# A change to a kernel

A Trainium2 kernel in raw Bass. Each change is traced through the code before it is run; then its result is given, and at the end why.

## The inputs

From the reference program:

~~~python
D_MODEL = 1024
BATCH = 1
SEQ = 512
DEPTH = 1
MEM_LEN = 256
MLA_HEADS = 8
MLA_NOPE_DIM = 64
MLA_ROPE_DIM = 32
MLA_V_DIM = 64
MLA_Q_LORA = 384
MLA_KV_LORA = 256
FOX_HEADS = 8
FOX_HEAD_DIM = 64
MEM_HEADS = 4
MEM_HEAD_DIM = 128
N_BRANCHES = 3
D_FF = 2816
BLOCK_Q = 128
ROPE_THETA = 10000.0
LN_EPS = 1e-5
RMS_EPS = 1e-6
DEEPNORM_ALPHA = (2.0 * DEPTH) ** 0.25
DEEPNORM_BETA = (8.0 * DEPTH) ** -0.25
MLA_W = MLA_HEADS * MLA_V_DIM
FOX_W = FOX_HEADS * FOX_HEAD_DIM
MEM_W = MEM_HEADS * MEM_HEAD_DIM
IN_COLS = MLA_Q_LORA + MLA_KV_LORA + MLA_ROPE_DIM + 3 * FOX_W + FOX_HEADS + MEM_W + N_BRANCHES * D_MODEL
kernel_name = "hybrid_mla_fox_memxattn_macaron_deepnorm"
_drawn_inputs = setup_inputs
def setup_inputs(seed: int = 0) -> dict:
    key = jax.random.key(seed)
    ks = jax.random.split(key, 32)
    L = DEPTH
    def nrm(k, shape, scale):
        return jax.random.normal(k, shape, jnp.float32) * scale
    x = nrm(ks[0], (BATCH, SEQ, D_MODEL), 1.0)
    mem = nrm(ks[1], (BATCH, MEM_LEN, D_MODEL), 1.0)
    start = jax.random.randint(ks[2], (BATCH, 1), 0, 1024, dtype=jnp.int32)
    positions = (start + jnp.arange(SEQ, dtype=jnp.int32)[None, :]).astype(jnp.int32)
    return {
        "x": x,
        "mem": mem,
        "positions": positions,
        "ln1_g": 1.0 + nrm(ks[3], (L, D_MODEL), 0.02),
        "ln1_b": nrm(ks[4], (L, D_MODEL), 0.02),
        "ffn1_w_in": nrm(ks[5], (L, D_MODEL, 2 * D_FF), D_MODEL ** -0.5),
        "ffn1_w_down": nrm(ks[6], (L, D_FF, D_MODEL), D_FF ** -0.5 * DEEPNORM_BETA),
        "w_in": nrm(ks[7], (L, D_MODEL, IN_COLS), D_MODEL ** -0.5),
        "b_gate": nrm(ks[8], (L, N_BRANCHES * D_MODEL), 0.01),
        "mla_q_norm": 1.0 + nrm(ks[9], (L, MLA_Q_LORA), 0.02),
        "mla_w_uq": nrm(ks[10], (L, MLA_Q_LORA, MLA_HEADS * (MLA_NOPE_DIM + MLA_ROPE_DIM)), MLA_Q_LORA ** -0.5),
        "mla_kv_norm": 1.0 + nrm(ks[11], (L, MLA_KV_LORA), 0.02),
        "mla_w_ukv": nrm(ks[12], (L, MLA_KV_LORA, MLA_HEADS * (MLA_NOPE_DIM + MLA_V_DIM)), MLA_KV_LORA ** -0.5),
        "fox_b_f": 2.0 + nrm(ks[13], (L, FOX_HEADS), 0.5),
        "mem_w_kv": nrm(ks[14], (L, D_MODEL, 2 * MEM_W), D_MODEL ** -0.5),
        "w_br_mla": nrm(ks[15], (L, MLA_W, D_MODEL), MLA_W ** -0.5),
        "w_br_fox": nrm(ks[16], (L, FOX_W, D_MODEL), FOX_W ** -0.5),
        "w_br_mem": nrm(ks[17], (L, MEM_W, D_MODEL), MEM_W ** -0.5),
        "w_out": nrm(ks[18], (L, D_MODEL, D_MODEL), D_MODEL ** -0.5 * DEEPNORM_BETA),
        "ln2_g": 1.0 + nrm(ks[19], (L, D_MODEL), 0.02),
        "ln2_b": nrm(ks[20], (L, D_MODEL), 0.02),
        "ffn2_w_in": nrm(ks[21], (L, D_MODEL, 2 * D_FF), D_MODEL ** -0.5),
        "ffn2_w_down": nrm(ks[22], (L, D_FF, D_MODEL), D_FF ** -0.5 * DEEPNORM_BETA),
        "ln3_g": 1.0 + nrm(ks[23], (L, D_MODEL), 0.02),
        "ln3_b": nrm(ks[24], (L, D_MODEL), 0.02),
    }
def setup_inputs(seed=0):
    import zlib
    import numpy as np
    out = dict(_drawn_inputs(seed))
    spreads = {}
    factors = {'ln1_g': 2.942,
     'b_gate': 34.779,
     'mla_q_norm': 8.0,
     'mla_kv_norm': 8.0,
     'fox_b_f': 3.046,
     'ln2_g': 2.806,
     'ln2_b': 2.919,
     'ln3_g': 8.443,
     'ln3_b': 8.278}
    for name, (base, spread) in spreads.items():
        noise = np.random.default_rng([zlib.crc32(name.encode()), seed]).standard_normal(out[name].shape)
        drawn = base * np.exp(spread * noise) if base else spread * noise
        out[name] = __import__('jax').numpy.asarray(drawn.astype(out[name].dtype))
    for name, factor in factors.items():
        out[name] = (out[name] * factor).astype(out[name].dtype)
    return out
~~~

## The kernel

This version passes the check below. Parts that the changes do not touch are left out, as marked.

~~~python
from contextlib import ExitStack
import numpy as np
import concourse.bass as bass
from concourse import mybir
F32 = mybir.dt.float32
F32R = mybir.dt.float32r
I32 = mybir.dt.int32
ALU = mybir.AluOpType
ACT = mybir.ActivationFunctionType
AX = mybir.AxisListType
P = 128
S, D, M = 512, 1024, 256
KD = D // P
NT = S // P
FF = 2816
NF = FF // P
HEADS, MEM_HEADS = 8, 4
NOPE, ROPE, DV = 64, 32, 64
QK_MLA = NOPE + ROPE
QL, KVL = 384, 256
KQ, KKV = QL // P, KVL // P
FOX_W = 512
ALPHA = 2.0 ** 0.25
# ... lines 24 to 33 left out
RING = 4
# ... lines 35 to 37 left out
B_MV = B_MK + 4
B_C = B_MV + 4
B_KF = B_C + KQ + KKV
# ... lines 41 to 46 left out
B_MG = B_FV2 + 2
# ... lines 48 to 50 left out
B_END = B_DN2 + NF
E_MK, E_MV, E_C, E_KF, E_MQ, E_FQK, E_UQ, E_K, E_V, E_FV, E_ALL = 0, 4, 6, 11, 13, 17, 25, 33, 41, 45, 49
J_MEM, J_MLA, J_FOX, J_END = 0, 4, 12, 20
# ... lines 54 to 56 left out
def shape_constants():
    c = np.zeros((P, 8), np.float32)
    half = ROPE // 2
# ... lines 60 to 68 left out
def layer_program(nc, x, mem, positions, ln1_g, ln1_b, ffn1_w_in, ffn1_w_down, w_in, b_gate,
                  mla_q_norm, mla_w_uq, mla_kv_norm, mla_w_ukv, fox_b_f, mem_w_kv, w_br_mla, w_br_fox,
                  w_br_mem, w_out, ln2_g, ln2_b, ffn2_w_in, ffn2_w_down, ln3_g, ln3_b, consts, out):
    with ExitStack() as ctx:
# ... lines 73 to 87 left out
        X = at("X", [P, NT, D], F32, 80 * K1)
        merged = at("merged", [P, KD, S], F32, 80 * K1)
        A = 96 * K1
# ... lines 91 to 93 left out
        Q = at("Q", [P, HEADS, S], F32, A)
        craw = at("craw", [P, KQ + KKV, S], F32, A)
# ... lines 96 to 98 left out
        cqhi = at("cqhi", [P, KQ, S], F32R, A + 20 * K1)
        cqlo = at("cqlo", [P, KQ, S], F32R, A + 26 * K1)
        V = at("V", [P, NT, 512], F32, A + 32 * K1)
        mv = at("mv", [P, 2, 512], F32, A + 32 * K1)
        rms = at("rms", [P, 2, S], F32, A + 36 * K1)
# ... lines 104 to 107 left out
        ckhi = at("ckhi", [P, KKV, S], F32R, A + 56 * K1)
        cklo = at("cklo", [P, KKV, S], F32R, A + 60 * K1)
# ... lines 110 to 116 left out
        T = PB + 5 * K1
        pthi = at("pthi", [P, 1024], F32R, T)
        ptlo = at("ptlo", [P, 1024], F32R, T + 4 * K1)
        res = at("res", [P, 2, D], F32, T)
        tabs = at("tabs", [P, 5, S], F32, 80 * K1)
        rtmp = at("rtmp", [P, S], F32, 90 * K1)
        G = T + 8 * K1
# ... lines 124 to 128 left out
        lng = at("lng", [P, D], F32, G)
        lnb = at("lnb", [P, D], F32, G + 4 * K1)
# ... lines 131 to 139 left out
        SM = Z + 3584
# ... lines 141 to 143 left out
        gq, bf = rms_gain[:, 0:KQ + KKV], rms_gain[:, 5:6]
        moments = at("moments", [P, 16], F32, SM + 160)
        stats = moments[:, 0:12].rearrange("p (a b) -> p a b", b=6)
        mvar, rstd = moments[:, 12:14], moments[:, 14:16]
# ... lines 148 to 151 left out
        ps = ctx.enter_context(nc.psum_tensor("ps", [P, 8, 512], F32))
        spill = nc.dram_tensor("spill_x1", (S, D), F32, kind="Internal").ap()
        def sem(name):
            return ctx.enter_context(nc.semaphore(name))
        w_raw = [sem(f"w_raw{i}") for i in range(RING)]
        w_hi, w_lo = sem("w_hi"), sem("w_lo")
        w_used = sem("w_used")
# ... lines 159 to 163 left out
        sp_out = sem("sp_out")
        f_rows = sem("f_rows")
        y_out = sem("y_out")
        pool_c = sem("pool_c")
        act_c = sem("act_c")
        t_done = sem("t_done")
        t_hi, t_lo = sem("t_hi"), sem("t_lo")
# ... lines 171 to 176 stand in the diff
        pj = sem("pj")
        sq_done, ss_done = sem("sq_done"), sem("ss_done")
        rm_sd, rm_r = sem("rm_sd"), sem("rm_r")
        cn, cn_hi, cn_lo = sem("cn"), sem("cn_hi"), sem("cn_lo")
        tb_v, tb_s = sem("tb_v"), sem("tb_s")
        fg_v, fg_s = sem("fg_v"), sem("fg_s")
        rp = sem("rp")
# ... lines 184 to 196 left out
        def wait(eng, s, v):
            if not isinstance(v, int) or v > 0:
                eng.wait_ge(s, v)
        def apart(eng, *held):
            if any(not isinstance(v, int) for v in held):
# ... lines 202 to 223 left out
        def before(br, i, p):
# ... lines 225 to 229 left out
            n, like, _ = block(B_MG + 16 * br + 2 * p - 2, i)
# ... lines 231 to 238 left out
        def _(sp):
            def load(b, src):
                n, like, lap = b
                apart(sp, n)
                wait(sp, w_lo, n - RING + 1)
# ... lines 244 to 246 left out
                sp.dma_start(dst, src).then_inc(w_raw[like % RING], 16)
# ... lines 248 to 269 left out
            sp.dma_start(cst[:], consts).then_inc(c_in, 16)
            first = up(B_UP1, ffn1_w_in)
            for t in range(2):
                sp.dma_start(X[:, t, :], xv[t]).then_inc(x_in[t], 16)
            load(block(B_UP1), kcols(ffn1_w_in, 0))
            for t in range(2, NT):
                sp.dma_start(X[:, t, :], xv[t]).then_inc(x_in[t], 16)
# ... lines 277 to 279 left out
            sp.dma_start(res[:, :, :], memv).then_inc(m_in, 16)
            with nc.allow_non_contiguous_dma(reason="small per-feature parameters"):
                sp.dma_start(bg[:], b_gate.rearrange("(c p) -> p c", p=P)).then_inc(k_in, 16)
                sp.dma_start(gq[:, 0:KQ], mla_q_norm.rearrange("(c p) -> p c", p=P)).then_inc(k_in, 16)
                sp.dma_start(gq[:, KQ:KQ + KKV], mla_kv_norm.rearrange("(c p) -> p c", p=P)).then_inc(k_in, 16)
                sp.dma_start(bf[0:HEADS, :], fox_b_f.rearrange("(p a) -> p a", a=1)).then_inc(k_in, 16)
            sp.dma_start(pos[64:96, :], positions.partition_broadcast(ROPE)).then_inc(k_in, 16)
# ... lines 287 to 299 left out
            for t in range(NT):
                wait(sp, lnc, 6 * (t + 1))
                sp.dma_start(spill[t * P:(t + 1) * P, :], X[:, t, :]).then_inc(sp_out, 16)
# ... lines 303 to 306 left out
            n, like, lap = block(B_KF)
            wait(sp, w_lo, n - RING + 1)
            kfv = raw[:, n % RING, :].rearrange("p (k m) -> p k m", m=P)
            sp.dma_start(kfv[:, :, 64:96], kcols(w_in, C_KPE, ROPE)).then_inc(w_raw[n % RING], 16)
            with nc.allow_non_contiguous_dma(reason="eight columns"):
                sp.dma_start(kfv[:, :, 96:104], kcols(w_in, C_FLOG, HEADS)).then_inc(kf_in, 16)
# ... lines 313 to 325 left out
            wait(sp, fg_v, 7)
            wait(sp, rp, 12)
            for r0, s0 in ((64, 1), (65, 2), (66, 0), (67, 0), (96, 0), (97, 0), (98, 3), (99, 4)):
                sp.dma_start(Kt[r0:r0 + 1, :, :], tabs[0:HEADS, s0, :]).then_inc(f_rows, 16)
            for b, (w_br, gate) in enumerate(((w_br_mem, 2), (w_br_mla, 0), (w_br_fox, 1))):
# ... lines 331 to 335 left out
            wait(sp, ms_lo, KD)
            wait(sp, sp_out, 16 * NT)
            for t in range(NT):
                sp.dma_start(X[:, t, :], spill[t * P:(t + 1) * P, :]).then_inc(x_in[t], 16)
# ... lines 340 to 345 left out
            wait(sp, lnc, 6 * 2 * NT)
            ln_params(ln3_g, ln3_b)
            with sp.Fori(2, NF // 2) as i:
                second(i)
            dn2 = down(B_DN2, ffn2_w_down)
            with sp.Fori(0, NF // 4) as i:
# ... lines 352 to 361 stand in the diff
            nc.gpsimd.memset(maskF[:], 0.0).then_inc(pool_c, 1)
            nc.gpsimd.memset(ones[:], 1.0).then_inc(pool_c, 1)
            pool.wait_ge(pool_c, 3)
            nc.gpsimd.affine_select(out=ident[:], in_=ident[:], compare_op=ALU.not_equal, fill=1.0, base=0,
                                    pattern=[[-1, P]], channel_multiplier=1).then_inc(pool_c, 1)
            nc.gpsimd.affine_select(out=maskF[:], in_=maskF[:], compare_op=ALU.is_ge, fill=NEG, base=0,
                                    pattern=[[-1, P]], channel_multiplier=1).then_inc(pool_c, 1)
            def low(b):
                n, like, lap = b
                v = wcols(like)
                pool.wait_ge(w_hi, n + 1)
                nc.gpsimd.tensor_tensor(v(wlo), v(raw), v(whi).bitcast(F32), ALU.subtract).then_inc(w_lo, 1)
# ... lines 374 to 381 left out
                for j in range(RING):
                    low(block(B_MG + 3 + j, i))
            for n in range(B_MG + 47, B_OUT + 3):
                low(block(n))
            with pool.Fori(0, (B_END - B_OUT - 3) // RING) as i:
                for j in range(RING):
# ... lines 388 to 393 stand in the diff
                n, like, lap = b
                v = wcols(like)
                act.wait_ge(w_raw[like % RING], lap * 16 + 16)
                if like == B_KF:
                    act.wait_ge(kf_in, 16)
                wait(act, w_used, n - RING + 1)
# ... lines 400 to 405 left out
            def sd(q):
                act.wait_ge(lnc, 6 * q + 3)
                nc.scalar.activation(rstd[:, q % 2:q % 2 + 1], mvar[:, 1:2], ACT.Sqrt,
                                     bias=cst[:, 2:3]).then_inc(ln_sd, 1)
            def up(b0, h0):
                def body(i):
                    for p in range(2):
                        na, la, _ = block(b0 + 2 * p, i)
                        f = i * 2 + p
                        act.wait_ge(w_used, na + 1)
                        wait(act, h_done, f + h0 - 1)
# ... lines 417 to 420 left out
            def hidden_hi(f, slot, h0, after=None):
                apart(act, f)
                act.wait_ge(h_done, f + h0 + 1)
                if after is not None:
                    act.wait_ge(w_used, after)
                nc.scalar.activation(hhi[:, slot, :], row(h, f), ACT.Copy).then_inc(hs_hi, 1)
            def ffn(b0, b1, h0, start):
# ... lines 428 to 433 left out
                with act.Fori(0, 4) as i:
                    for j in range(RING):
                        n, _, _ = block(b1 + j, i)
# ... lines 437 to 441 left out
            def evac(dst, src, done_sem, done, **kw):
                act.wait_ge(done_sem, done)
                nc.scalar.activation(dst, src, ACT.Identity if kw else ACT.Copy, **kw).then_inc(ev, 1)
# ... lines 445 to 539 left out
            def head(kind, J, hd, pair, p, more, nxt, a, b, after=lambda qt: None):
                j = J(0)
                src = v_source(kind, hd)
                apart(act, j)
                wait(act, pv_done, j)
                nc.scalar.activation(v_parts(kind)[0], src, ACT.Copy).then_inc(sv_hi, 1)
                def probs_hi(kb):
                    w = S if kind == "mem" else S - P * kb
                    off = PT_OFF[kind != "mem"][kb]
                    act.wait_ge(pt_done, pt_first(j) + kb + 1)
                    nc.scalar.activation(pthi[:, off:off + w], ps[:, 2 + kb % 2, 0:w],
                                         ACT.Copy).then_inc(ph_done, 1)
                probs_hi(0)
                probs_hi(1)
                after(-1)
                for qt in range(NT):
                    if qt >= 2 and kind != "mem":
                        probs_hi(qt)
                    if more:
                        exponentials(kind, J(1), 1 - p, qt)
                    after(qt)
                if nxt is not None:
                    stage(*nxt)
                a()
                apart(act, j)
                act.wait_ge(pv_done, j + 1)
                if kind == "mem":
                    nc.scalar.activation(MQ[:, hd, :], ps[:, 4 + p, :], ACT.Copy).then_inc(o_done, 1)
                else:
                    t = Q if kind == "mla" else FQK
                    nc.scalar.activation(rows(t, 64 * p, 64 * p + 64, pair), ps[64:128, 4 + p, :],
                                         ACT.Copy).then_inc(oc_done, 1)
                b()
            memory_query(0)
            stage("mem", 0, 0, 0, 0)
            for c, width in enumerate((QL, KVL)):
                act.wait_ge(ss_done, c + 1)
                nc.scalar.activation(rms[:, c, :], ps[:, 2 + c, :], ACT.Sqrt, scale=1.0 / width,
                                     bias=cst[:, 3:4]).then_inc(rm_sd, 1)
# ... lines 579 to 586 left out
            for hd in range(MEM_HEADS):
                n = B_FQK + 2 * hd
                def fill_a():
                    evac(FQK[:, 2 * hd, :], ps[:, 6, :], w_used, n + 1)
                    high(block(n + 4))
                def fill_b():
                    evac(FQK[:, 2 * hd + 1, :], ps[:, 7, :], w_used, n + 2)
                    high(block(n + 5))
                    if hd in (1, 2):
                        for c in (range(KQ) if hd == 1 else range(KQ, KQ + KKV)):
                            act.wait_ge(cn, c + 1)
                            dst = cqhi[:, c, :] if c < KQ else ckhi[:, c - KQ, :]
                            nc.scalar.activation(dst, craw[:, c, :], ACT.Copy).then_inc(cn_hi, 1)
                nxt = ("mem", hd + 2, hd + 2, 0, hd % 2) if hd + 2 < MEM_HEADS else None
                head("mem", lambda d: hd + d, hd, None, hd % 2, hd + 1 < MEM_HEADS, nxt, fill_a, fill_b)
            def split_hi(src, br, c):
                act.wait_ge(o_done, (MEM_HEADS, J_FOX, J_END)[br])
# ... lines 604 to 609 stand in the diff
            for n in range(B_UQ, B_UQ + KQ):
                high(block(n + 4))
            nc.scalar.activation(kh[64:96, :], kf[64:96, :], ACT.Copy).then_inc(kr, 1)
            for n in (B_FV, B_FV + 1):
                high(block(n + 4))
            for c in range(4):
                split_hi(MQ, 0, c)
            for hd in range(HEADS):
                evac(Kt[0:NOPE, hd, :], ps[0:NOPE, hd % 4, :], pj, HEADS + hd)
            for t in range(NT):
                evac(V[:, t, :], ps[:, t, :], *((pj, 2 * HEADS + t) if t < 3 else (w_used, B_UKV + KKV)))
            act.wait_ge(rp, 12)
            act.wait_ge(ev, E_V + NT)
            stage("mla", J_MLA, 0, 0, 0)
            for n in (B_UKV, B_UKV + 1, B_FV2):
                high(block(n + 4))
# ... lines 626 to 633 stand in the diff
                apart(act, g)
                act.wait_ge(w_used, n + 1)
                wait(act, mg_done, g)
                bank = 6
                bcol = (2, 0, 1)[br] * 8
                b_ap = bg[:, bcol + d:bcol + d + 1] if isinstance(d, int) else bg[:, bass.ds(d + bcol, 1)]
                nc.scalar.activation(sig[:], ps[:, bank, :], ACT.Tanh, scale=0.5, bias=b_ap).then_inc(sg_done, 1)
            def branch_heads(kind, br, j0):
                def body(i, last=False):
                    for p in range(2):
                        hd = i * 2 + p
                        prev = before(br, i, p)
                        def after(qt):
                            if prev is not None and qt == -1:
                                n, _, b, d, g = prev
# ... lines 649 to 660 stand in the diff
                            nxt = ("fox", J_FOX + p, p, 0, p) if kind == "mla" else None
                        head(kind, lambda d: i * 2 + (j0 + p + d), hd, i, p, kind == "mla" or not (last and p == 1),
                             nxt, a, lambda: None, after)
                body(0)
# ... lines 665 to 671 stand in the diff
            gate(b, n, d, g)
            high(block(n + 4))
            for c in range(4):
                split_hi(FQK, 2, c)
            high(block(n + 5))
            def merge(i):
                for p in range(2):
                    n, _, _ = block(B_MG + 32 + 2 * p, i)
# ... lines 680 to 702 left out
            with act.Fori(0, 4) as i:
                for j in range(RING):
                    n, _, _ = block(B_DN2 + j, i)
# ... lines 706 to 713 left out
        def _(dve):
            def turned_lo(g, t):
                dve.wait_ge(t_hi, g + 1)
                nc.vector.tensor_tensor(xlo[:, :, t * P:(t + 1) * P],
                                        ps[:, 2 * t:2 * t + 2, :].rearrange("p a (k m) -> p (a k) m", m=P),
                                        xhi[:, :, t * P:(t + 1) * P].bitcast(F32), ALU.subtract).then_inc(t_lo, 1)
            def norm(q):
                t = q % NT
                r = res[:, q % 2, :]
                yv = ps[:, 2 * t:2 * t + 2, :].rearrange("p a n -> p (a n)")
                if t < NT - 1:
                    dve.wait_ge(y_done, (NT - 1) * (q // NT) + t + 1)
                else:
                    dve.wait_ge(w_used, (B_MK, B_UP2, B_END)[q // NT])
# ... lines 728 to 733 stand in the diff
                nc.vector.bn_stats(stats[:, 1, :], r[:, 512:1024]).then_inc(lnc, 1)
                dve.wait_ge(lnc, 6 * q + 2)
# ... lines 736 to 741 stand in the diff
                                               ALU.add).then_inc(lnc, 1)
            def up(b0, h0):
                def body(i):
                    for p in range(2):
                        nb, _, _ = block(b0 + 2 * p + 1, i)
                        f = i * 2 + p
                        dve.wait_ge(sl_done, f + h0 + 1)
                        dve.wait_ge(w_used, nb + 1)
                        nc.vector.scalar_tensor_tensor(row(h, f), stmp[:, p, :], 0.5, ps[:, 2 * p + 1, :],
                                                       ALU.mult, ALU.mult).then_inc(h_done, 1)
                return body
            def hidden_lo(f, slot, h0):
                dve.wait_ge(hs_hi, f + h0 + 1)
                nc.vector.tensor_tensor(hlo[:, slot, :], row(h, f), hhi[:, slot, :].bitcast(F32),
                                        ALU.subtract).then_inc(hs_lo, 1)
            def ffn(b0, b1, h0, start):
                body = up(b0, h0)
# ... lines 759 to 771 left out
            for kb in range(2):
                dve.wait_ge(t_hi, NT + kb + 1)
                nc.vector.tensor_tensor(mTlo[:, :, kb * P:(kb + 1) * P],
                                        ps[:, 4 + 2 * kb:6 + 2 * kb, :].rearrange("p a (k m) -> p (a k) m", m=P),
                                        mThi[:, :, kb * P:(kb + 1) * P].bitcast(F32), ALU.subtract).then_inc(t_lo, 1)
# ... lines 777 to 793 left out
            nc.vector.tensor_scalar(tabs[R, 0, :], pos[R, :], cst[R, 0:1], None, ALU.mult).then_inc(tb_v, 1)
            dve.wait_ge(tb_v, 1)
            nc.vector.tensor_scalar(tabs[R, 1, :], tabs[R, 0, :], 1.0 / two_pi, magic, ALU.mult, ALU.add).then_inc(tb_v, 1)
            dve.wait_ge(tb_v, 2)
            nc.vector.tensor_scalar(tabs[R, 1, :], tabs[R, 1, :], magic, None, ALU.subtract).then_inc(tb_v, 1)
            for n, c in enumerate(parts):
                dve.wait_ge(tb_v, 3 + n)
                nc.vector.scalar_tensor_tensor(tabs[R, 0, :], tabs[R, 1, :], -c, tabs[R, 0, :], ALU.mult,
                                               ALU.add).then_inc(tb_v, 1)
# ... lines 803 to 805 left out
            for c in range(KQ + KKV):
                dve.wait_ge(ev, E_C + c + 1)
                nc.vector.tensor_tensor(csq[:, c, :], craw[:, c, :], craw[:, c, :], ALU.mult).then_inc(sq_done, 1)
            for n, (a, b) in enumerate(((0, 1), (3, 4), (0, 2))):
                dve.wait_ge(sq_done, KQ + KKV + (n if n == 2 else 0))
                nc.vector.tensor_tensor(csq[:, a, :], csq[:, a, :], csq[:, b, :], ALU.add).then_inc(sq_done, 1)
            swap = [(k + ROPE // 2) % ROPE for k in range(ROPE)]
            def rotate(v, t, sin, cos, before):
                wait(dve, rp, before)
                nc.vector.stream_shuffle(t, v, swap).then_inc(rp, 1)
                dve.wait_ge(rp, before + 1)
                nc.vector.tensor_tensor(t, t, sin, ALU.mult).then_inc(rp, 1)
                nc.vector.tensor_tensor(v, v, cos, ALU.mult).then_inc(rp, 1)
                dve.wait_ge(rp, before + 3)
                nc.vector.tensor_tensor(v, v, t, ALU.add).then_inc(rp, 1)
            dve.wait_ge(tb_s, 3)
            dve.wait_ge(ev, E_KF + 2)
# ... lines 823 to 826 left out
            nc.vector.scalar_tensor_tensor(tabs[H8, 3, :], kf[H8, :], 0.0, tabs[H8, 2, :], ALU.min,
                                           ALU.subtract).then_inc(fg_v, 1)
            dve.wait_ge(fg_v, 2)
            nc.vector.tensor_tensor_scan(tabs[H8, 0, :], tabs[H8, 4, :], tabs[H8, 3, :], 0.0, ALU.add,
                                         ALU.add).then_inc(fg_v, 1)
# ... lines 832 to 834 left out
            nc.vector.tensor_tensor(tabs[H8, 2, :], tabs[H8, 0, :], tabs[H8, 1, :], ALU.subtract).then_inc(fg_v, 1)
            nc.vector.tensor_scalar(tabs[H8, 3, :], tabs[H8, 1, :], -1.0, None, ALU.mult)
            dve.wait_ge(fg_v, 5)
            nc.vector.tensor_scalar(tabs[H8, 4, :], tabs[H8, 2, :], -1.0, None, ALU.mult).then_inc(fg_v, 1)
# ... lines 839 to 854 left out
            def v_source(kind, hd):
# ... lines 856 to 858 left out
                if isinstance(hd, int):
                    return t[:, :, hd * DV:(hd + 1) * DV]
                return t[:, :, bass.ds(hd * DV, DV)]
            def row_max(kind, j, p, qt):
                nk = M if kind == "mem" else P * (qt + 1)
                dve.wait_ge(s_done, j * 4 + qt + 1)
                nc.vector.tensor_reduce(nmax[:, 4 * p + qt:4 * p + qt + 1], ps[:, qt % 2, 0:nk], AX.X, ALU.max,
                                        negate=True).then_inc(mx_done, 1)
            def normalise(kind, j, p, qt):
                nk = M if kind == "mem" else P * (qt + 1)
                off = M * qt if kind == "mem" else P * qt * (qt + 1) // 2
                col = slice(4 * p + qt, 4 * p + qt + 1)
                dve.wait_ge(ex_done, j * 4 + qt + 1)
                nc.vector.reciprocal(rinv[:, col], rsum[:, col]).then_inc(rc_done, 1)
                dve.wait_ge(rc_done, j * 4 + qt + 1)
                nc.vector.tensor_scalar(prob[p][:, off:off + nk], prob[p][:, off:off + nk], rinv[:, col], None,
                                        ALU.mult).then_inc(pn_done, 1)
            def first_softmax(kind, j):
                for qt in range(NT):
                    row_max(kind, j, 0, qt)
# ... lines 879 to 885 stand in the diff
                high, low = v_parts(kind)
                nc.vector.tensor_tensor(low, src, high.bitcast(F32), ALU.subtract).then_inc(sv_lo, 1)
                def probs_lo(kb):
                    w = S if kind == "mem" else S - P * kb
                    off = PT_OFF[kind != "mem"][kb]
                    dve.wait_ge(ph_done, pt_first(j) + kb + 1)
                    nc.vector.tensor_tensor(ptlo[:, off:off + w], ps[:, 2 + kb % 2, 0:w],
                                            pthi[:, off:off + w].bitcast(F32), ALU.subtract).then_inc(pl_done, 1)
                probs_lo(0)
                probs_lo(1)
                for qt in range(NT):
                    if qt >= 2 and kind != "mem":
                        probs_lo(qt)
                    if more:
                        row_max(kind, J(1), 1 - p, qt)
                        if qt:
                            normalise(kind, J(1), 1 - p, qt - 1)
                    if between is not None:
# ... lines 904 to 916 stand in the diff
                    nc.vector.tensor_tensor(o, ps[0:64, 4 + p, :], o, ALU.add).then_inc(o_done, 1)
            dve.wait_ge(ev, E_MQ + 1)
            stage("mem", 0, 0, 0, 0)
# ... lines 920 to 944 stand in the diff
                                        ALU.subtract).then_inc(os_lo, 1)
            dve.wait_ge(w_used, B_UQ + KQ)
            for half in range(2):
                hs = slice(4 * half, 4 * half + 4)
                dve.wait_ge(ev, E_UQ + 4 * half + 4)
                rotate(Q[R, hs, :], Kt[R, hs, :], tabs[R, 2:3, :].to_broadcast([ROPE, 4, S]),
                       tabs[R, 3:4, :].to_broadcast([ROPE, 4, S]), 4 + 4 * half)
            dve.wait_ge(kr, 1)
            nc.vector.tensor_tensor(kl[64:96, :], kf[64:96, :], kh[64:96, :].bitcast(F32), ALU.subtract).then_inc(kr, 1)
# ... lines 954 to 959 left out
            def merge(br, n, d, g, ybank):
                dve.wait_ge(sg_done, g + 1)
                dve.wait_ge(w_used, n + 1)
                if br == 0:
                    nc.vector.scalar_tensor_tensor(row(merged, d), sig[:], 1.0, ps[:, ybank, :], ALU.add,
                                                   ALU.mult).then_inc(mg_done, 1)
                else:
                    nc.vector.scalar_tensor_tensor(sig[:], sig[:], 1.0, ps[:, ybank, :], ALU.add, ALU.mult).then_inc(mt_done, 1)
                    dve.wait_ge(mt_done, g - 8 + 1)
                    nc.vector.tensor_tensor(row(merged, d), row(merged, d), sig[:], ALU.add).then_inc(mg_done, 1)
            def merge_before(br, i, p):
                prev = before(br, i, p)
                if prev is not None:
                    n, _, b, d, g = prev
                    merge(b, n + 1, d, g, 7)
            def branch_heads(kind, br, j0):
                def body(i, last=False):
                    for p in range(2):
                        hd = i * 2 + p
                        def fill():
                            merge_before(br, i, p)
                            if br == 1 and isinstance(i, int) and hd == 0:
                                for c in range(4):
                                    split_lo(Q, 1, c)
                        if not last:
                            nxt = (kind, i * 2 + (j0 + p + 2), i * 2 + (p + 2), i + 1, p)
                        else:
                            nxt = ("fox", J_FOX + p, p, 0, p) if kind == "mla" else None
                        head(kind, lambda d: i * 2 + (j0 + p + d), hd, i, p, kind == "mla" or not (last and p == 1),
                             nxt, fill)
# ... lines 990 to 998 left out
            with dve.Fori(0, 4) as i:
                for p in range(2):
                    n, _, _ = block(B_MG + 32 + 2 * p + 1, i)
                    d = i * 2 + p
                    merge(2, n, d, i * 2 + (16 + p), (7, 5)[p])
                    dve.wait_ge(ms_hi, d + 1)
                    nc.vector.scalar_tensor_tensor(row(mlo, d), row(merged, d), 0.5, row(mhi, d).bitcast(F32),
                                                   ALU.mult, ALU.subtract).then_inc(ms_lo, 1)
# ... lines 1007 to 1014 stand in the diff
            def wv(t, like, m=P):
                return t[:, like % RING, :].rearrange("p (k m) -> p k m", m=m)
            def three(k):
                return ((0, 0), (0, 1), (1, 0))[k]
            def product(m, like, out_ap, rh, rl, last, cols=slice(0, P)):
                k, (a, b) = m // 3, three(m % 3)
                return mm(out_ap, wv((whi, wlo)[a], like)[:, k, cols], (rh, rl)[b](k), start=m == 0, stop=m == last)
            def feature_block(b, bank, cols=slice(0, P), rh=None, rl=None, width=S):
                n, like, _ = b
                pe.wait_ge(w_lo, n + 1)
                rh = rh or (lambda k: xhi[:, k, :])
                rl = rl or (lambda k: xlo[:, k, :])
                rows_out = cols.stop - cols.start
                for m in range(3 * KD):
                    ins = product(m, like, ps[0:rows_out, bank, 0:width], rh, rl, 3 * KD - 1, cols)
                ins.then_inc(w_used, 1)
            def turn(g, src, bank, ready=None):
                for k in range(KD):
# ... lines 1033 to 1041 stand in the diff
            def up(b0, h0):
                def body(i):
                    for p in range(2):
                        f = i * 2 + p
                        wait(pe, h_done, f + h0 - 1)
                        feature_block(block(b0 + 2 * p, i), 2 * p)
                        feature_block(block(b0 + 2 * p + 1, i), 2 * p + 1)
                return body
            def first_up(b0, g, between=()):
                for half in range(2):
                    cols = slice(half * (S // 2), (half + 1) * (S // 2))
                    pe.wait_ge(t_lo, g + 2 * half + 2)
                    for j in range(RING):
                        if half == 0:
                            pe.wait_ge(w_lo, b0 + j + 1)
                        for m in range(3 * KD):
                            ins = product(m, b0 + j, ps[:, j, cols], lambda k: xhi[:, k, cols],
                                          lambda k: xlo[:, k, cols], 3 * KD - 1)
                        if half == 1:
                            ins.then_inc(w_used, 1)
                        if half == 0 and j % 2 == 1 and between:
                            turn_tile(1, between[j // 2])
            def hidden(slot):
                return (lambda t: hhi[:, slot, t * P:(t + 1) * P]), (lambda t: hlo[:, slot, t * P:(t + 1) * P])
            def turn_tile(L, t):
                pe.wait_ge(lnc, 6 * (L * NT + t + 1))
# ... lines 1068 to 1073 stand in the diff
                            pe.wait_ge(w_lo, b0 + c + 1)
                        ins = token_block(b0 + c, t, sh, sl, False, c == RING - 1)
                        if t == NT - 1:
                            ins.then_inc(w_used, 1)
                        if t < NT - 1 and c == RING - 1:
                            ins.then_inc(y_done, 1)
                        if t + c == 3 and t >= 2 and L < 2:
                            turn_tile(L, t - 2)
            def down(b1, h0, L):
                def one(b, f, slot, first):
                    n, like, _ = b
                    pe.wait_ge(hs_lo, f + h0 + 1)
                    pe.wait_ge(w_lo, n + 1)
                    sh, sl = hidden(slot)
                    order = (2, 3, 0, 1) if first else range(NT)
                    for t in order:
                        if first and t == 0:
                            pe.wait_ge(h_done, h0 + NF)
                        ins = token_block(like, t, sh, sl, first, False)
                    ins.then_inc(w_used, 1)
# ... lines 1094 to 1120 left out
            pe.wait_ge(ev, E_MK + 2)
            for j in range(4):
                n, like, _ = block(B_MV + j)
# ... lines 1124 to 1130 left out
                ins.then_inc(w_used, 1)
# ... lines 1132 to 1134 left out
            for j in range(KQ + KKV):
                pe.wait_ge(ev, E_MK + min(j + 3, 4))
                feature_block(block(B_C + j), j + 2)
            feature_block(block(B_KF), 7, cols=slice(64, 104))
            def memory_query(j):
                pe.wait_ge(ev, (E_C + 3, E_C + 4, E_C + 5, E_KF + 2)[j])
                feature_block(block(B_MQ + j), 4 + j)
            memory_query(0)
            pe.wait_ge(ev, E_C + 2)
            pe.wait_ge(sq_done, KQ + KKV + 3)
# ... lines 1145 to 1147 left out
            def logits(kind, j, qt):
# ... lines 1149 to 1154 left out
                wait(pe, ex_done, j * 4 + (qt - 1))
# ... lines 1156 to 1163 left out
            def head(kind, J, p, nxt, fill, cuts):
# ... lines 1165 to 1182 left out
                def values(kb):
# ... lines 1184 to 1193 left out
                    hi, lo = pthi[:, off:off + w], ptlo[:, off:off + w]
# ... lines 1195 to 1238 left out
            for hd in range(MEM_HEADS):
                def fill(lo, hi):
                    for m in range(lo, hi):
                        k, m1 = m // 24, m % 24
                        n = B_FQK + 2 * hd + k
                        if m1 == 0:
                            pe.wait_ge(w_lo, n + 1)
                            pe.wait_ge(ev, (E_MQ + 3 + k) if hd == 0 else E_FQK + 2 * (hd - 1) + k + 1)
                        ins = product(m1, n, ps[:, 6 + k, :], lambda k: xhi[:, k, :], lambda k: xlo[:, k, :], 23)
                        if m1 == 23:
                            ins.then_inc(w_used, 1)
# ... lines 1250 to 1269 left out
            def fox_values(j, tiles=range(NT)):
                n = B_FV + j if j < 2 else B_FV2 + j - 2
                pe.wait_ge(w_lo, n + 1)
                for t in tiles:
                    for k in range(2):
                        for a, b in ((0, 0), (0, 1), (1, 0)):
                            ins = mm(ps[:, 4 + t, :], (xhi, xlo)[a][:, 2 * j + k, t * P:(t + 1) * P],
                                     wv((whi, wlo)[b], n, 512)[:, k, :], start=j == 0 and k == 0 and a + b == 0,
                                     stop=j == 3 and k == 1 and a == 1)
                if tiles[-1] == NT - 1:
                    ins.then_inc(w_used, 1)
# ... lines 1281 to 1337 left out
            for kind, br, j0 in (("mla", 0, J_MLA), ("fox", 1, J_FOX)):
                def two_heads(i, last=False):
                    for p in range(2):
                        prev = before(br, i, p)
                        ng, lg, _ = block(B_MG + 16 * br + 2 * p, i)
                        def fill(lo, hi):
                            for m in range(lo, hi):
                                if m >= 12:
                                    gate_part(m - 12, ng, lg, i * 2 + (8 * br + p))
                                elif prev is not None:
                                    n, like, b, _, g = prev
                                    branch_part(m, n + 1, like + 1, b, g)
                        nxt = kind if not (last and p == 1) else ("fox" if kind == "mla" else None)
# ... lines 1351 to 1356 left out
            n, like, b, _, g = before(2, 0, 0)
            for m in range(12):
                branch_part(m, n + 1, like + 1, b, g)
            with pe.Fori(0, 4) as i:
                for p in range(2):
                    ng, lg, _ = block(B_MG + 32 + 2 * p, i)
# ... lines 1363 to 1405 left out
~~~

## The check

Each version is built for the chip and then run in the instruction-level simulator with its race detector on. The run must end, and the outputs must be finite and agree with the reference within bounds. A version can fail by a data race, a semaphore race, a deadlock, NaN or inf, wrong values, a read of memory that it has not written, or a refusal by the build. The simulator fills memory that was never written with NaN and refuses most reads of bytes that still belong to an earlier tile.

## Change 1, to the kernel above

~~~diff
--- before.py
+++ after.py
@@ -171,6 +171,8 @@
         sl_done, h_done = sem("sl_done"), sem("h_done")
         hs_hi, hs_lo = sem("hs_hi"), sem("hs_lo")
         y_done = sem("y_done")
+        x3_gain, x3_done = sem("x3_gain"), sem("x3_done")
+        fin = sem("fin")
         lnc = sem("lnc")
         ln_sd = sem("ln_sd")
         ev = sem("ev")
@@ -352,10 +354,14 @@
                 dn2(i)
             for f in range(NF // 4 * 4, NF):
                 load(block(B_DN2 + f), down_rows(ffn2_w_down, f * P))
-            for t in range(NT):
-                wait(sp, lnc, 6 * (2 * NT + t + 1))
+            for t in range(NT - 1):
+                sp.wait_ge(x3_done, t + 1)
                 sp.dma_start(out[t * P:(t + 1) * P, :], X[:, t, :]).then_inc(y_out, 16)
-            sp.wait_ge(y_out, 16 * NT)
+            for half in range(2):
+                sp.wait_ge(fin, 6 + 2 * half)
+                cols = slice(512 * half, 512 * (half + 1))
+                sp.dma_start(out[3 * P:4 * P, cols], X[:, 3, cols]).then_inc(y_out, 16)
+            sp.wait_ge(y_out, 16 * (NT + 1))
         @blk.gpsimd
         def _(pool):
             nc.gpsimd.memset(ident[:], 0.0).then_inc(pool_c, 1)
@@ -388,6 +394,12 @@
                     low(block(B_OUT + 3 + j, i))
             for n in range(B_OUT + 3 + (B_END - B_OUT - 3) // RING * RING, B_END):
                 low(block(n))
+            for t in range(NT - 1):
+                pool.wait_ge(lnc, 6 * (2 * NT + t) + 6)
+                r = res[:, t % 2, :]
+                nc.gpsimd.tensor_tensor(r, r, lng[:], ALU.mult).then_inc(x3_gain, 1)
+                pool.wait_ge(x3_gain, t + 1)
+                nc.gpsimd.tensor_tensor(X[:, t, :], r, lnb[:], ALU.add).then_inc(x3_done, 1)
         @blk.scalar
         def _(act):
             def high(b):
@@ -604,6 +616,7 @@
                 if br:
                     act.wait_ge(w_used, B_MG + 16 * br)
                 nc.scalar.activation(ohi[:, c, :], src[:, c, :], ACT.Copy).then_inc(os_hi, 1)
+            act.wait_ge(cn_lo, KQ + KKV)
             for hd in range(HEADS):
                 evac(Q[0:QK_MLA, hd, :], ps[0:QK_MLA, hd % 4, :],
                      *((pj, hd + 1) if hd < 7 else (w_used, B_UQ + KQ)))
@@ -626,8 +639,10 @@
             for qt in range(NT):
                 exponentials("mla", J_MLA, 0, qt)
             stage("mla", J_MLA + 1, 1, 0, 1)
-            for t in (2, 0, 3, 1):
+            def fox_values(t):
                 evac(FV[:, t, :], ps[:, 4 + t, :], w_used, B_FV2 + 2)
+            fox_values(2)
+            fox_values(0)
             high(block(B_FV2 + 5))
             act.wait_ge(kr, 2)
             def gate(br, n, d, g):
@@ -649,12 +664,16 @@
                                 gate(b, n, d, g)
                             if prev is not None and qt == 1:
                                 high(block(B_MG + 16 * br + 2 * p + 2, i))
+                            if isinstance(i, int) and i == p == 0 and br == 1 and qt >= 2:
+                                for c in (2 * qt - 4, 2 * qt - 3):
+                                    split_hi(Q, 1, c)
+                            if isinstance(i, int) and i == p == br == 0 and qt in (0, 1):
+                                fox_values(3 - 2 * qt)
                         def a():
                             if prev is not None:
                                 high(block(B_MG + 16 * br + 2 * p + 3, i))
-                            if br == 1 and isinstance(i, int) and hd == 0:
-                                for c in range(4):
-                                    split_hi(Q, 1, c)
+                            elif br == 0:
+                                act.wait_ge(ev, E_ALL)
                         if not last:
                             nxt = (kind, i * 2 + (j0 + p + 2), i * 2 + (p + 2), i + 1, p)
                         else:
@@ -665,7 +684,6 @@
                 with act.Fori(1, 3) as i:
                     body(i)
                 body(3, True)
-            act.wait_ge(ev, E_ALL)
             branch_heads("mla", 0, J_MLA)
             branch_heads("fox", 1, J_FOX)
             n, _, b, d, g = before(2, 0, 0)
@@ -728,6 +746,7 @@
                 dve.wait_ge(x_in[t], 32 if q >= NT else 16)
                 dve.wait_ge(g_in, 32 * (q // NT + 1))
                 wait(dve, lnc, 6 * q)
+                wait(dve, x3_done, q - 2 * NT - 1)
                 nc.vector.scalar_tensor_tensor(r, X[:, t, :], ALPHA, yv, ALU.mult, ALU.add).then_inc(lnc, 1)
                 dve.wait_ge(lnc, 6 * q + 1)
                 nc.vector.bn_stats(stats[:, 0, :], r[:, 0:512])
@@ -736,6 +755,11 @@
                 nc.vector.bn_aggr(mvar, moments[:, 0:12]).then_inc(lnc, 1)
                 dve.wait_ge(ln_sd, q + 1)
                 nc.vector.reciprocal(rstd[:, q % 2:q % 2 + 1], rstd[:, q % 2:q % 2 + 1]).then_inc(lnc, 1)
+                if q >= 2 * NT:
+                    dve.wait_ge(lnc, 6 * q + 4)
+                    nc.vector.tensor_scalar(r, r, mvar[:, 0:1], rstd[:, q % 2:q % 2 + 1], ALU.subtract,
+                                            ALU.mult).then_inc(lnc, 2)
+                    return
                 nc.vector.scalar_tensor_tensor(r, r, mvar[:, 0:1], lng[:], ALU.subtract, ALU.mult).then_inc(lnc, 1)
                 dve.wait_ge(lnc, 6 * q + 5)
                 nc.vector.scalar_tensor_tensor(X[:, t, :], r, rstd[:, q % 2:q % 2 + 1], lnb[:], ALU.mult,
@@ -879,7 +903,7 @@
                     if qt:
                         normalise(kind, j, 0, qt - 1)
                 normalise(kind, j, 0, NT - 1)
-            def head(kind, J, hd, pair, p, more, nxt, fill, between=None):
+            def head(kind, J, hd, pair, p, more, nxt, fill=None, between=None):
                 j = J(0)
                 src = v_source(kind, hd)
                 dve.wait_ge(sv_hi, j + 1)
@@ -904,13 +928,11 @@
                         between(qt)
                 if more:
                     normalise(kind, J(1), 1 - p, NT - 1)
-                if kind != "mem":
+                if fill is not None:
                     fill()
                 if nxt is not None:
                     stage(*nxt)
-                if kind == "mem":
-                    fill()
-                else:
+                if kind != "mem":
                     o = rows(Q if kind == "mla" else FQK, 64 * p, 64 * p + 64, pair)
                     apart(dve, j)
                     dve.wait_ge(oc_done, J(1 - J_MLA))
@@ -920,25 +942,22 @@
             first_softmax("mem", 0)
             stage("mem", 1, 1, 0, 1)
             for hd in range(MEM_HEADS):
-                def reciprocal_rms(part):
-                    cols = slice(part * P, (part + 1) * P)
-                    dve.wait_ge(rm_sd, hd + 1)
-                    nc.vector.reciprocal(rms[:, hd, cols], rms[:, hd, cols]).then_inc(rm_r, 1)
-                def fill():
-                    if hd in (1, 2):
-                        cs = range(KQ) if hd == 1 else range(KQ, KQ + KKV)
+                def between(qt):
+                    if hd < 2:
+                        cols = slice(qt * P, (qt + 1) * P)
+                        dve.wait_ge(rm_sd, hd + 1)
+                        nc.vector.reciprocal(rms[:, hd, cols], rms[:, hd, cols]).then_inc(rm_r, 1)
+                    for c in (((), (), (), ()), ((0,), (1,), (2,), ()), ((), (), (3,), (4,)), ((), (), (), ()))[hd][qt]:
                         dve.wait_ge(rm_r, NT * hd)
-                        for c in cs:
-                            nc.vector.scalar_tensor_tensor(craw[:, c, :], craw[:, c, :], gq[:, c:c + 1],
-                                                           rms[:, 0 if c < KQ else 1, :], ALU.mult,
-                                                           ALU.mult).then_inc(cn, 1)
-                        for c in cs:
-                            hi, lo = (cqhi[:, c, :], cqlo[:, c, :]) if c < KQ else (ckhi[:, c - KQ, :], cklo[:, c - KQ, :])
-                            dve.wait_ge(cn_hi, c + 1)
-                            nc.vector.tensor_tensor(lo, craw[:, c, :], hi.bitcast(F32), ALU.subtract).then_inc(cn_lo, 1)
+                        nc.vector.scalar_tensor_tensor(craw[:, c, :], craw[:, c, :], gq[:, c:c + 1],
+                                                       rms[:, 0 if c < KQ else 1, :], ALU.mult,
+                                                       ALU.mult).then_inc(cn, 1)
+                    for c in (((), (), (), ()), ((), (), (), ()), ((0,), (1,), (2,), ()), ((3,), (4,), (), ()))[hd][qt]:
+                        hi, lo = (cqhi[:, c, :], cqlo[:, c, :]) if c < KQ else (ckhi[:, c - KQ, :], cklo[:, c - KQ, :])
+                        dve.wait_ge(cn_hi, c + 1)
+                        nc.vector.tensor_tensor(lo, craw[:, c, :], hi.bitcast(F32), ALU.subtract).then_inc(cn_lo, 1)
                 nxt = ("mem", hd + 2, hd + 2, 0, hd % 2) if hd + 2 < MEM_HEADS else None
-                head("mem", lambda d: hd + d, hd, None, hd % 2, hd + 1 < MEM_HEADS, nxt, fill,
-                     reciprocal_rms if hd < 2 else None)
+                head("mem", lambda d: hd + d, hd, None, hd % 2, hd + 1 < MEM_HEADS, nxt, between=between)
             def split_lo(src, br, c):
                 dve.wait_ge(os_hi, 4 * br + c + 1)
                 nc.vector.tensor_tensor(olo[:, c, :], src[:, c, :], ohi[:, c, :].bitcast(F32),
@@ -1007,8 +1026,32 @@
             TG2 = TG1 + NT
             layer_norm(1, TG2)
             ffn(B_UP2, B_DN2, NF, 0)
-            for t in range(NT):
+            for t in range(NT - 1):
                 norm(2 * NT + t)
+            q = 3 * NT - 1
+            halves = [slice(0, 512), slice(512, 1024)]
+            dve.wait_ge(x3_done, 2)
+            dve.wait_ge(lnc, 6 * q)
+            for h2 in range(2):
+                if h2 == 0:
+                    dve.wait_ge(y_done, 3 * (NT - 1) + 1)
+                else:
+                    dve.wait_ge(w_used, B_END)
+                nc.vector.scalar_tensor_tensor(res[:, 1, halves[h2]], X[:, 3, halves[h2]], ALPHA, ps[:, 6 + h2, :],
+                                               ALU.mult, ALU.add).then_inc(fin, 1)
+                dve.wait_ge(fin, h2 * 2 + 1)
+                nc.vector.bn_stats(stats[:, h2, :], res[:, 1, halves[h2]]).then_inc(fin, 1)
+            dve.wait_ge(fin, 4)
+            nc.vector.bn_aggr(mvar, moments[:, 0:12]).then_inc(lnc, 3)
+            dve.wait_ge(ln_sd, q + 1)
+            nc.vector.reciprocal(rstd[:, 1:2], rstd[:, 1:2]).then_inc(lnc, 1)
+            for h2 in range(2):
+                r = res[:, 1, halves[h2]]
+                nc.vector.scalar_tensor_tensor(r, r, mvar[:, 0:1], lng[:, halves[h2]], ALU.subtract,
+                                               ALU.mult).then_inc(fin, 1)
+                dve.wait_ge(fin, 2 * h2 + 5)
+                nc.vector.scalar_tensor_tensor(X[:, 3, halves[h2]], r, rstd[:, 1:2], lnb[:, halves[h2]], ALU.mult,
+                                               ALU.add).then_inc(fin, 1)
         @blk.tensor
         def _(pe):
             mm = nc.tensor.matmul
@@ -1033,9 +1076,9 @@
                     ins = nc.tensor.transpose(ps[:, bank + k // 4, (k % 4) * P:(k % 4 + 1) * P],
                                               src[:, k * P:(k + 1) * P], ident[:])
                 ins.then_inc(t_done, 1)
-            def token_block(like, t, sh, sl, start, stop):
+            def token_block(like, t, sh, sl, start, stop, halves=(0, 1)):
                 for a, b in ((sh, whi), (sh, wlo), (sl, whi)):
-                    for half in range(2):
+                    for half in halves:
                         ins = mm(ps[:, 2 * t + half, :], a(t), b[:, like % RING, half * 512:(half + 1) * 512],
                                  start=start and a is sh and b is whi, stop=stop and a is sl)
                 return ins
@@ -1068,6 +1111,15 @@
                 turn(NT + 2 + L * NT + t, X[:, t, :], 2 * t)
             def finish(b0, sources, L):
                 for t in range(NT):
+                    if L == 2 and t == NT - 1:
+                        for half in range(2):
+                            for c, (sh, sl, _, _) in enumerate(sources):
+                                ins = token_block(b0 + c, t, sh, sl, False, c == RING - 1, (half,))
+                                if half == 1:
+                                    ins.then_inc(w_used, 1)
+                            if half == 0:
+                                ins.then_inc(y_done, 1)
+                        return
                     for c, (sh, sl, ready, count) in enumerate(sources):
                         if t == 0:
                             pe.wait_ge(ready, count)
~~~

### Trace

1. The diff, in order.
   - Semaphores `x3_gain`, `x3_done`, `fin` are added.
   - sp: output tiles 0-2 wait on `x3_done`. Tile 3 goes out in two column halves on `fin` 6 and 8. The last `y_out` wait is 16*5.
   - pool: after its last `low`, it multiplies `res[:, t%2]` by `lng` and adds `lnb` into `X[:, t]`, t = 0..2.
   - act: a `cn_lo` wait before the Q evacuations. FV tiles 3 and 1 move into the first MLA head. `split_hi(Q,1,c)` moves to qt 2 and 3 of the first FoX head. The `E_ALL` wait moves into `a()`.
   - dve: a short `norm` for q >= 8, memory-head work spread over `between(qt)`, and an unrolled q = 11.
   - pe: `token_block` takes `halves`; `finish` splits tile 3 of L = 2 by bank.

2. `lnc` counts in `norm`, q = 8. It starts at 48. The scale-add gives 49, the second `bn_stats` 50, `bn_aggr` 51 (= 6q+3, which `sd` awaits), the reciprocal 52. DVE waits 6q+4 = 52, and `tensor_scalar` adds 2, giving 54. Pool waits 6*(8+0)+6 = 54. For q = 9 and 10 the ends are 60 and 66, matching pool's t = 1 and 2. The last waits for `mvar` and `rstd` are covered by 52. Only DVE increments `lnc`, in order.

3. Does DVE overwrite `res` while pool still reads it? `wait(dve, x3_done, q - 2*NT - 1)` gives -1, 0, 1 for q = 8, 9, 10. q = 10 reuses slot 0 after pool's tile 0. q = 11 uses slot 1 and waits `x3_done` 2, so tile 1 is finished. Pool's own read-after-write has `pool.wait_ge(x3_gain, t + 1)`. `lng` and `lnb` were awaited by DVE on `g_in` before its `lnc` increments, so pool inherits that order. The operands are SBUF fp32, never PSUM, so they are legal for GpSimd. Closed.

4. Can pool's tail block an earlier producer? It follows every `low` up to `B_END`, and those do not depend on q >= 8. Output DMAs wait `x3_done` 1, 2, 3, each raised by the add that writes `X[:, t]`.

5. PE, tile 3 of L = 2. `y_done` is 9 after t = 0, 1, 2 (3+3+3). Half 0 covers c = 0..3 into bank 6, then `y_done` becomes 10. Half 1 covers c = 0..3 into bank 7 and adds four to `w_used`, reaching `B_END`. DVE waits `3 * (NT - 1) + 1` = 10 and reads only `ps[:, 6]`. PE is then in bank 7, a different bank, so the collision rule of the Trainium skill's PSUM page is kept. Bank 7 is read after `w_used` `B_END`. `start` is False, and each bank still gets the same products in the same order. The weights stay because no load follows the blocks up to `B_END`; `w_used` rises only in half 1.

6. `fin` on DVE: scale-add 1, wait 1, stats 2, scale-add 3, wait `h2 * 2 + 1` = 3, stats 4, wait 4. `bn_aggr` adds 3: 66 to 69 = 6*11+3, so `sd(11)` fires. The reciprocal gives 70. Final half 0: 5, wait 5, then 6. Half 1: 7, wait 7, then 8. sp waits 6 and 8, each met by the write to its own half. `y_out` totals 3+2 = 5 transfers. Nobody printed needs `lnc` 72 any more.

7. Suspicion: the last op reads `rstd[:, 1:2]` without a wait on `lnc` 70. The Trainium skill's Vector page warns that a same-engine read-after-write needs a semaphore or an intervening op. Between reciprocal and reader stands another DVE op whose completion is awaited (`fin` 5), on a strict FIFO engine. The first `bn_stats` in `norm` is likewise covered by the second's count. `mvar` is safe through `ln_sd`, which act raises after `lnc` 69. The missing `x_in[3]` and `g_in` waits were already taken at q = 7 and q = 8..10. `lnc` 66 covers `X[:, 3]` and the old moments.

8. Memory heads. hd 0 raises `rm_r` to 4 and hd 1 to 8. hd 1 normalises c = 0, 1, 2 after `rm_r` 4; hd 2 normalises c = 3, 4 at qt 2, 3 after 8. Act's `fill_b` at hd 1 waits `cn` 1..3, and at hd 2 waits 4, 5; both are issued in DVE's same head without needing act's `fill_b`. Low parts come at hd 2 (`cn_hi` 1, 2, 3) and hd 3 (4, 5), after act's previous `fill_b`. No cycle.

9. Q and craw both start at A. c = 3, 4 are now read in hd 3 while act could start writing Q. `act.wait_ge(cn_lo, KQ + KKV)` holds those evacuations to 5, raised at hd 3 qt 1. DVE reaches that point with `cn_hi` already 5, so it ends. PE's own cn waits are left out, but the thresholds are all still reached in order.

10. FV evacuations keep the order 2, 0, 3, 1: before the heads, then `3 - 2*qt` = 3 and 1. MLA head 0 accumulates into bank 4 and gates into bank 6, which tiles 0 and 2 have left. Banks 7 and 5 are needed by head 1. Act's evacuations precede its exponentials for qt 2, 3, on which the probabilities of head 1 depend, and act's `E_ALL` wait precedes `sv_hi` of head 1. Could PE await `E_ALL` too early? PE's waits are left out. Nothing printed shows such a wait, and the partial order 2, 0, 3, 1 suits the banks.

11. `split_hi(Q,1,c)` at qt 2: c = 0, 1; at qt 3: c = 2, 3. It needs `o_done` 12, reached at the end of MLA head 7, and `w_used` `B_MG + 16`, raised by branch part m = 11 in PE's fill of this head. Would PE need act's `probs_hi(3)` first? The cuts are left out. The fill's first 12 of 36 units are the ones needed, and act has already supplied exponentials 0..2 and `probs_hi` 0..2. The printed lines form no cycle. `ohi` is overwritten only after its last reader. DVE's `split_lo` still waits `os_hi`.

12. DVE's `head` calls `fill` before `stage` for MLA and FoX as before; memory heads pass none. Signatures match.

13. Weighing: every count resolves. The riskiest new access is act's write of Q over craw, closed by the `cn_lo` wait of 5. The remaining doubt is PE's unseen waits around steps 10 and 11, where a deadlock would show. The forecast is a pass.

Verdict before the run: it passes the check (chance of passing: 84 in 100).

### Result

The version passed the check.

## Why change 1 passed

A near version failed with a data race:

~~~text
RaceCondition: Single-core race (core 0)
WRITE(Q_59) without proper synchronization with prior op READ(craw_60) which is DVE instruction #195, but this WRITE is only synchronized with DVE instructions through #194.
Prior Instruction I-2835 : DVE TensorTensor wait:S[cn_hi]>=4 out=[dt.float32r@cklo_74_set:[[1024, 128], [1, 512]]] in=[dt.float32@craw_60_set+1536:[[2560, 128], [1, 512]], dt.float32@ckhi_73_set:[[1024, 128], [1, 512]]] op=AluOpType.subtract  update:S[cn_lo]++1
Current Instruction I-1235 : ACT Activation wait:S[pj]>=4 out=[dt.float32@Q_59_set+1536:[[4096, 96], [1, 512]]] in=[dt.float32@ps_set+1536:[[4096, 96], [1, 512]], 0, 1, 0] func=ActivationFunctionType.Copy  update:S[ev]++1
~~~

From that version to this one:

~~~diff
--- before.py
+++ after.py
@@ -617,4 +617,5 @@
                     act.wait_ge(w_used, B_MG + 16 * br)
                 nc.scalar.activation(ohi[:, c, :], src[:, c, :], ACT.Copy).then_inc(os_hi, 1)
+            act.wait_ge(cn_lo, KQ + KKV)
             for hd in range(HEADS):
                 evac(Q[0:QK_MLA, hd, :], ps[0:QK_MLA, hd % 4, :],
~~~

`Q` and `craw` are both placed at `A`, so `evac(Q[0:QK_MLA, hd, :], ...)` overwrites `craw`. Before the change, DVE made every low part of c = 3, 4 in the `fill` of memory head 2. Now they come in head 3: `((3,), (4,), (), ())` under `between`, at qt 0 and 1. Act's own queue passes head 3 without waiting for them.

The near version lacks `act.wait_ge(cn_lo, KQ + KKV)`. Its message names the pair. I-2835 waits `cn_hi` 4, reads `craw` at +1536 elements, which is c = 3, and writes `cklo`. I-1235 waits `pj` 4 and writes `Q` at +1536, which is hd = 3: the same bytes. Act was ordered only through DVE #194, and the read is #195.

In this version `cn_lo` must reach 5, and each increment rides on a subtract that reads `craw`. Both late reads therefore finish before the first `Q` write. DVE has what those subtracts need: act raised `cn_hi` 4 and 5 in `fill_b` of hd = 2. The rule comes from the message: a write needs a wait that covers the other engine's last read of those bytes.

On a chip. No chip run of this version is shown, and a pass in the simulator leaves that open.

The trace in hindsight. The forecast was right. Step 9 decided it: it found the shared base `A`, the late reads and the wait for 5.

Step 11's "The fill's first 12 of 36 units are the ones needed" holds: `fill` runs `branch_part` for m below 12 and `gate_part(m - 12, ...)` after, and one feature block has 3*KD = 24 products, so 12 + 24 = 36. The cuts that place these units within the head are left out. Steps 9, 10 and 11 rested on PE waits and cuts not printed. The pass settles for the simulator that no deadlock or bank race arises there.

To carry over. When reads of a buffer move later on one engine, find every tensor that shares its bytes and check that its next writer is behind a wait or an explicit drain that covers the last moved read.
